# A change to a kernel

A Trainium2 kernel in raw Bass. Each change is traced through the code before it is run; then its result is given, and at the end why.

## The inputs

From the reference program:

~~~python
D_MODEL = 1024
BATCH = 1
SEQ = 256
DEPTH = 1
HEAD_DIM = 64
SWA_Q_HEADS = 8
SWA_KV_HEADS = 2
SWA_GROUP = SWA_Q_HEADS // SWA_KV_HEADS
WINDOW = 128
FOX_HEADS = 4
MLA_HEADS = 4
MLA_Q_RANK = 256
MLA_KV_RANK = 128
MLA_NOPE_DIM = 64
MLA_ROPE_DIM = 32
MLA_V_DIM = 64
ROPE_THETA = 10000.0
REL_BUCKETS = 32
REL_MAX_DIST = 128
D_FF = 2816
CONV_WIDTH = 3
Q_BLOCK = 128
EPS = 1e-6
NEG_INF = -1e30
SWA_WIDTH = SWA_Q_HEADS * HEAD_DIM
FOX_WIDTH = FOX_HEADS * HEAD_DIM
MLA_WIDTH = MLA_HEADS * MLA_V_DIM
MIX_WIDTH = SWA_WIDTH + FOX_WIDTH + MLA_WIDTH
SWA_COLS = (SWA_Q_HEADS + 2 * SWA_KV_HEADS) * HEAD_DIM
FOX_COLS = 3 * FOX_HEADS * HEAD_DIM + FOX_HEADS
MLA_COLS = MLA_Q_RANK + MLA_KV_RANK + MLA_ROPE_DIM
IN_COLS = SWA_COLS + FOX_COLS + MLA_COLS
MLA_QK_DIM = MLA_NOPE_DIM + MLA_ROPE_DIM
GLA_HEADS = 4
GLA_DK = 64
GLA_DV = 128
GLA_KEY_W = GLA_HEADS * GLA_DK
GLA_VAL_W = GLA_HEADS * GLA_DV
GLA_GATE_RANK = 16
GLA_GATE_NORMALIZER = 16.0
GLA_CHUNK = 64
def setup_inputs(seed=0):
    out = dict(first_inputs(seed))
    for name, value in second_inputs(seed + 1).items():
        if name != "x":
            out[name + "_2"] = value
    return out
def setup_inputs(seed=0):
    import zlib
    import numpy as np
    out = dict(_drawn_inputs(seed))
    spreads = {}
    factors = {'swa_sinks': 3.383,
     'b_alpha_2': 4.084,
     'gla_norm_g_2': 3.243,
     'pool_scale_2': 3.422,
     'b_router_group_2': 17.685,
     'b_router_expert_2': 27.131,
     'norm2_g_2': 2.881}
    for name, (base, spread) in spreads.items():
        noise = np.random.default_rng([zlib.crc32(name.encode()), seed]).standard_normal(out[name].shape)
        drawn = base * np.exp(spread * noise) if base else spread * noise
        out[name] = __import__('jax').numpy.asarray(drawn.astype(out[name].dtype))
    for name, factor in factors.items():
        out[name] = (out[name] * factor).astype(out[name].dtype)
    return out
~~~

## The kernel

This version passes the check below. Parts that the changes do not touch are left out, as marked.

~~~python
import math
from contextlib import ExitStack
import numpy as np
import concourse.bass as bass
from concourse import mybir
from concourse.alu_op_type import AluOpType as ALU
P = 128
S = 256
TT = S // P
D = 1024
KD = D // P
HD = 64
SWA_HEADS, SWA_KV, FOX_HEADS, MLA_HEADS = 8, 2, 4, 4
# ... lines 14 to 17 left out
MLA_QK = NOPE + ROPE
# ... lines 19 to 23 left out
FF_TILES = D_FF // P
# ... lines 25 to 34 left out
EXPERTS = GROUPS * PER_GROUP
# ... lines 36 to 38 left out
CH = 32
# ... lines 40 to 43 left out
HALF_K = KD // 2
NORM_PARTS = (2, 4, 2, 2, 2, 2, 2, 2, 2, 8, 2, 1, 1)
WHOLE = (2, 3, 4)
FINAL = 11
# ... lines 48 to 64 left out
LEFT = D // 2
# ... lines 66 to 101 left out
class Chain:
    def __init__(self, engine, sem):
        self.engine, self.sem, self.n, self.extra = engine, sem, 0, 0
    def mark(self, instruction):
        instruction.then_inc(self.sem, 1)
        self.n += 1
    def sync(self):
        self.engine.wait_ge(self.sem, self.n + self.extra)
# ... lines 110 to 112 left out
def build(nc, x_in, units_in, const_in, vec_in, rows_in, small_in, bias_in, out):
# ... lines 114 to 116 left out
    MUL, ADD, SUB, MAX, MIN, EQ, GT = ALU.mult, ALU.add, ALU.subtract, ALU.max, ALU.min, ALU.is_equal, ALU.is_gt
    ds = bass.ds
    mm = nc.tensor.matmul
    ctx = ExitStack()
    with ctx:
        def sb(name, shape, dt=fp32):
            return ctx.enter_context(nc.sbuf_tensor(name, shape, dt))
        def sem(name):
# ... lines 125 to 128 left out
        with nc.sbuf_tensor("rows", [P, RC.size], fp32) as rows:
# ... lines 130 to 134 left out
        X = sb("X", [P, TT, D])
        with nc.sbuf_tensor("HN", [P, TT, D], fp32) as HN:
            pass
        third_high = sb("third_high", [P, UNIT], f32r)
        with nc.sbuf_tensor("HT", [P, KD, S], fp32) as HT:
            pass
        XW = sb("xw", [P, 2, KD, CH])
# ... lines 142 to 145 left out
        rstd = sb("rstd", [P, len(NORM_PARTS), 8])
# ... lines 147 to 153 left out
        psum = ctx.enter_context(nc.psum_tensor("psum", [P, 8, 512], fp32))
        with nc.sbuf_tensor("arena", [P, ARENA], fp32) as arena:
# ... lines 156 to 187 left out
        def r_(name):
            return rows[:, RC[name]]
        def s_(name):
            return small[:, SC[name]]
        ident, ones, tri, stri, btri = c_("ident"), c_("ones"), c_("tri"), c_("stri"), c_("btri")
# ... lines 193 to 267 left out
        with nc.sbuf_tensor("tables_ahead", [P, A.at], fp32):
            with nc.sbuf_tensor("slot_onehot", [P, TT, SLOTS], f32r) as PGR:
# ... lines 270 to 276 left out
        TW = A.tile((MORE + 1) * 2 * EXPERTS)
# ... lines 278 to 280 left out
        x_loaded, const_loaded, vec_loaded, rows_loaded, small_loaded = map(
            sem, ("x_loaded", "const_loaded", "vec_loaded", "rows_loaded", "small_loaded"))
        ident_loaded, second_loaded = sem("ident_loaded"), sem("second_loaded")
        unit_loaded = [sem(f"unit_loaded{i}") for i in range(RING)]
        unit_used = sem("unit_used")
        squares_summed, eps_added, rstd_ready = map(sem, ("squares_summed", "eps_added", "rstd_ready"))
        hn_dve, hn_act, tr_done, ht_dve, ht_act = map(sem, ("hn_dve", "hn_act", "tr_done", "ht_dve", "ht_act"))
        x_ready, y_done, t2_ready = sem("x_ready"), sem("y_done"), sem("t2_ready")
        half_done = sem("half_done")
        bias_loaded = sem("bias_loaded")
        evac_dve, evac_act = sem("evac_dve"), sem("evac_act")
        lat_hn, lat_tr, lat_ct, lat_up, q_split, qk_rot, qk_tr, qmt_sb, kmt_sb = map(
            sem, ("lat_hn", "lat_tr", "lat_ct", "lat_up", "q_split", "qk_rot", "qk_tr", "qmt_sb", "kmt_sb"))
        fz_ready, flog_ready, flf_ready, ft_sb, fq_sb, fk_sb, fox_pads = map(
            sem, ("fz_ready", "flog_ready", "flf_ready", "ft_sb", "fq_sb", "fk_sb", "fox_pads"))
        group_tr, gt_dve, gt_act = map(sem, ("group_tr", "gt_dve", "gt_act"))
        s_done, s_read, mx_ready, exp_done, pt_done, pt_sb, pv_done, o_sb = map(
            sem, ("s_done", "s_read", "mx_ready", "exp_done", "pt_done", "pt_sb", "pv_done", "o_sb"))
        hi_ready, lo_ready, ht_hi, ht_lo, af_parts = map(sem, ("hi_ready", "lo_ready", "ht_hi", "ht_lo", "af_parts"))
        tap_last, gate_conv, gelu_done, act_ready = map(
            sem, ("tap_last", "gate_conv", "gelu_done", "act_ready"))
        al_done, al_sb, z_done, z_abs, z_log, la_ready, bc_done, exps_done = map(
            sem, ("al_done", "al_sb", "z_done", "z_abs", "z_log", "la_ready", "bc_done", "exps_done"))
        rank_hi, rank_lo, ot_hi, ot_lo, yp_hi, yp_lo = map(
            sem, ("rank_hi", "rank_lo", "ot_hi", "ot_lo", "yp_hi", "yp_lo"))
        g_dve, g_act, kend_tr, kend_sb, v_sb, st_done, st_sb, inc_done, states_ready, o_done, ohn_ready = map(
            sem, ("g_dve", "g_act", "kend_tr", "kend_sb", "v_sb", "st_done", "st_sb", "inc_done",
                  "states_ready", "o_done", "ohn_ready"))
        merged_hi, merged_lo = sem("merged_hi"), sem("merged_lo")
        ot_tr, ot_sb, pool_in, pool_sums, pm_ready, pool_done, yp_sb, merged = map(
            sem, ("ot_tr", "ot_sb", "pool_in", "pool_sums", "pm_ready", "pool_done", "yp_sb", "merged"))
        lg_done, top_in, top_exp, m_ready, rank_done, pg_ready = map(
            sem, ("lg_done", "top_in", "top_exp", "m_ready", "rank_done", "pg_ready"))
        last_product = sem("last_product")
        total_ready, tasks_ready = sem("total_ready"), sem("tasks_ready")
        xs_done, xs_dve, xs_act = map(sem, ("xs_done", "xs_dve", "xs_act"))
        hn_hi, hn_lo = sem("hn_hi"), sem("hn_lo")
        table_in, table_done, table_sb = map(sem, ("table_in", "table_done", "table_sb"))
        pad_zero, starts_ready, xw_ready, sums_sb, folded, silu_done, ae_ready = map(
            sem, ("pad_zero", "starts_ready", "xw_ready", "sums_sb", "folded", "silu_done", "ae_ready"))
        y_hi, y_lo, scattered = map(sem, ("y_hi", "y_lo", "scattered"))
# ... lines 322 to 331 stand in the diff
        slots = [ring[:, k, :] for k in range(RING)]
        slot_loaded = list(unit_loaded)
        loaded_ahead = [len(range(k, U_EXP, RING)) for k in range(RING)]
        expert_slots = [(U_EXP + k) % RING for k in range(RING)] + list(range(RING, DEEP))
        slots += [more_units[:, k, :] for k in range(DEEP - RING - 2)] + [hn_space, rows_space]
        slot_loaded += [ident_loaded, vec_loaded, bias_loaded, const_loaded, small_loaded, rows_loaded]
        loaded_ahead += [1] * (DEEP - RING)
        def unit(engine, n, i=0):
            if n < U_EXP:
                engine.wait_ge(unit_loaded[n % RING], 16 * (n // RING + 1) + 16 * i)
                return ring[:, n % RING, :]
            at = expert_slots[(n - U_EXP) % DEEP]
            engine.wait_ge(slot_loaded[at], 16 * (loaded_ahead[at] + (n - U_EXP) // DEEP + 1) + 16 * i)
            return slots[at]
        def splits(n):
            return n - U_FFN + 1
        def gate_of(e):
            return U_EXP if e == 0 else U_EXP - 1 + 3 * e
        def down_of(e):
            return UNITS - 1 if e == EXPERTS - 1 else U_EXP + 4 + 3 * e
# ... lines 352 to 355 left out
        def split_hi(act, n, i=0):
            w = unit(act, n, i)
            if slot_free_at(n) is not None:
                act.wait_ge(unit_used, i * RING + slot_free_at(n))
            nc.scalar.activation(parts_slot(n)[0], w, ACT.Copy).then_inc(hi_ready, 1)
# ... lines 361 to 371 left out
        def _(sp):
            sp.dma_start(X[:, 0, :], x_in[:, 0, :]).then_inc(x_loaded, 16)
            sp.dma_start(X[:, 1, :], x_in[:, 1, :]).then_inc(second_loaded, 16)
            sp.dma_start(vec[:, :], vec_in).then_inc(vec_loaded, 16)
            for n in range(RING):
                sp.dma_start(ring[:, n, :], units_in[n]).then_inc(unit_loaded[n], 16)
                if n == 1:
                    sp.dma_start(rows[:, :], rows_in.to_broadcast([P, RC.size])).then_inc(rows_loaded, 16)
                    sp.dma_start(bias, bias_in).then_inc(bias_loaded, 16)
                if n == 3:
                    sp.dma_start(const[:, P:], const_in[:, P:]).then_inc(const_loaded, 16)
                    sp.dma_start(small[:, :], small_in).then_inc(small_loaded, 16)
            rounds = (U_EXP - RING) // RING
            with sp.Fori(0, rounds) as i:
                for k in range(RING):
                    sp.wait_ge(unit_used, i * RING + (k + 1))
                    sp.dma_start(ring[:, k, :], units_in[ds(i * RING + (RING + k), 1)]
                                 .rearrange("a p n -> p (a n)")).then_inc(unit_loaded[k], 16)
            for n in range(RING + rounds * RING, U_EXP):
                sp.wait_ge(unit_used, n - RING + 1)
                sp.dma_start(ring[:, n % RING, :], units_in[n]).then_inc(unit_loaded[n % RING], 16)
            for k in range(DEEP):
                at = expert_slots[k]
                if k < RING:
                    sp.wait_ge(unit_used, U_EXP + k - RING + 1)
                if k == DEEP - 1:
                    sp.wait_ge(xs_done, 8)
                sp.dma_start(slots[at], units_in[U_EXP + k]).then_inc(slot_loaded[at], 16)
            with sp.Fori(0, (UNITS - U_EXP) // DEEP - 1) as i:
                for k in range(DEEP):
                    at = expert_slots[k]
                    sp.wait_ge(unit_used, i * DEEP + (U_EXP + k + 1))
                    sp.dma_start(slots[at], units_in[ds(i * DEEP + (U_EXP + DEEP + k), 1)]
                                 .rearrange("a p n -> p (a n)")).then_inc(slot_loaded[at], 16)
            sp.wait_ge(total_ready, 1)
            total = sp.value_load(totali[0:1, 0:1], min_val=0, max_val=TASKS)
            with sp.If(total > 0):
                sp.wait_ge(tasks_ready, 1)
                with sp.Fori(0, total) as t:
                    sp.wait_ge(unit_used, t + UNITS)
                    for k in range(3):
                        u = sp.value_load(taski[0:1, ds(t + k * TASKS, 1)], min_val=0, max_val=UNITS - 1)
                        sp.dma_start(ring[:, k, :], units_in[ds(u, 1)]
# ... lines 415 to 423 stand in the diff
        def _(pe):
            busy_with = HT[:, :, :].rearrange("p a b -> p (a b)")
            def stay_busy(count, bank=0, data=busy_with, n=512):
                for _ in range(count):
                    mm(psum[:, bank, 0:n], ident, data[:, 0:n], start=True, stop=True)
            def transposes(stage):
                for tt in range(TT):
# ... lines 431 to 436 left out
                    src = X if stage == 4 else HN
                    for b in range(KD // 2):
                        for k in range(2):
                            at = k * S + tt * P
                            last = nc.tensor.transpose(psum[:, b, at:at + P],
                                                       src[:, tt, (2 * b + k) * P:(2 * b + k + 1) * P], ident)
# ... lines 443 to 447 left out
            def feature_quarter(bank, w, q, first=False):
                half = q // 2
                for k in range(4 * (q % 2), 4 * (q % 2) + 4):
                    if first and half == 0 and k % 2 == 0:
                        ht_ready(0, k)
                    last = mm(psum[:, bank, half * S:half * S + S], w[:, k * FF_CHUNK + half * P:k * FF_CHUNK + half * P + P],
                              HT[:, k, :], start=k == 0, stop=k == KD - 1)
                return last
            def token_quarter(bank, w, q, n=256):
                tt = q // 2
                for k in range(4 * (q % 2), 4 * (q % 2) + 4):
                    last = mm(psum[:, bank, tt * S:tt * S + n], HT[:, k, tt * P:(tt + 1) * P],
                              w[:, k * FF_CHUNK:k * FF_CHUNK + n], start=k == 0, stop=k == KD - 1)
                return last
            def key_value_unit(bank, w):
                for q in range(2):
                    feature_quarter(bank, w, q, first=True)
                for tt in range(TT):
                    for k in range(KD):
                        last = mm(psum[:, bank, S + tt * P:S + (tt + 1) * P], HT[:, k, tt * P:(tt + 1) * P],
                                  w[:, k * FF_CHUNK + P:k * FF_CHUNK + 2 * P], start=k == 0, stop=k == KD - 1)
                return last
            def rows_out(n0, count, lhs, ready=None):
                for j in range(count):
                    if ready is not None:
                        pe.wait_ge(ready, max(j + 1, 2))
                    w = unit(pe, n0 + j)
                    for kk in range(2):
                        for tt in range(TT):
                            for n in range(2):
                                last = mm(psum[:, 4 + 2 * tt + n, :], lhs[:, 2 * j + kk, tt * P:(tt + 1) * P],
# ... lines 479 to 483 left out
            stay_busy(3, 4, X[:, 0, :], 256)
            transposes(0)
            def logits(s):
                if s >= 2:
                    pe.wait_ge(s_read, s - 1)
                for qb in range(TT):
# ... lines 490 to 500 left out
                    last = mm(o, l, r, start=True, stop=True)
# ... lines 502 to 510 left out
            def values(s):
# ... lines 512 to 524 left out
                mm(o[:, HD:P], PT[:, s % 2, 2, :], v[1], start=False, stop=True).then_inc(pv_done, 1)
# ... lines 526 to 537 left out
            key_value_unit(4, unit(pe, U_PROJ)).then_inc(unit_used, 1)
# ... lines 539 to 599 left out
            mm(psum[:, 7, :], CKT[:, 0:P], s_("ukv"), start=True, stop=True).then_inc(lat_up, 1)
# ... lines 601 to 608 left out
            mm(psum[:, 4, :], CKT[:, P:S], s_("ukv"), start=True, stop=True).then_inc(lat_up, 1)
# ... lines 610 to 877 left out
            for tt in range(TT):
                for k in range(KD):
                    if tt == 0 and k % 2 == 0:
                        ht_ready(4, k)
                    last = mm(psum[:, 4, tt * NR:(tt + 1) * NR], HT[:, k, tt * P:(tt + 1) * P], wr[:, k, :],
# ... lines 883 to 887 left out
            mm(psum[:, 5, 2 * EXPERTS:4 * EXPERTS], ones, both, start=True, stop=True)
            mm(psum[:, 5, 0:2 * EXPERTS], stri, both, start=True, stop=True).then_inc(rank_done, 1)
# ... lines 890 to 892 left out
            for g in range(8):
# ... lines 894 to 897 left out
                for bank, m, slots in gathered(g):
                    for tt in range(TT):
                        for part in (HNH, HNL):
                            last = mm(bank, part[:, tt, m * P:(m + 1) * P], PGR[:, tt, slots],
                                      start=tt == 0 and part is HNH, stop=tt == TT - 1 and part is HNL)
                last.then_inc(xs_done, 1)
            def expert_up(x, w, ks):
                for k in ks:
                    a, r = k % HALF_K * 2 * D_EXP, CH * (k % QUADS)
                    last = mm(psum[r:r + CH, 0, :], x[:, k, :], w[:, a:a + 2 * D_EXP], start=k < QUADS,
                              stop=k >= KD - QUADS)
                return last
            def expert_fold():
                for b in range(4):
                    last = mm(psum[:, 1, b * CH:(b + 1) * CH], TS[:, b * P:(b + 1) * P], c_("fold"), start=True,
                              stop=True)
                return last
            def expert_down(w, banks=(2, 2), at=0, size=512):
                for n in range(2):
                    for f in range(2):
                        a, r = f * D + n * 512 + at, (2 * n + f) * CH
                        last = mm(psum[r:r + CH, banks[n], 0:size], AE[:, f, :], w[:, a:a + size], start=True, stop=True)
                return last
            def scatter(par, tt, bank, first=False, final=False, columns=slice(0, 512)):
                for part in range(2):
                    for n in range(2):
                        rows_of = slice(n * HD, (n + 1) * HD)
                        last = mm(psum[:, bank + n, columns], W[rows_of, par, tt * P:(tt + 1) * P],
                                  YH[rows_of, par, part * 512 + columns.start:part * 512 + columns.stop],
                                  start=first and part == 0, stop=final and part == 1)
                return last
            def table(bank, at):
                for tt in range(TT):
                    for a in range(TOP_K):
                        last = mm(psum[:, bank, at:at + 2 * EXPERTS], RH[:, tt, a, :], RW[:, tt, a, :],
                                  start=tt == 0 and a == 0, stop=tt == TT - 1 and a == TOP_K - 1)
                return last
            def experts(e, i=0):
                x = XW[:, (e + 1) % 2]
                pe.wait_ge(xw_ready, i * TURN + (e + 2))
                pe.wait_ge(sums_sb, i * TURN + (e + 1))
                for g in range(2):
                    expert_up(x, unit(pe, gate_of(e + 1) + g, i), range(g * HALF_K, (g + 1) * HALF_K)
                              ).then_inc(unit_used, 1)
                if e == 0:
                    pe.wait_ge(table_sb, 1)
                w = unit(pe, down_of(e), i)
                pe.wait_ge(ae_ready, i * TURN + (e + 1))
                if e >= 1:
                    pe.wait_ge(y_lo, i * TURN + e)
                expert_down(w).then_inc(unit_used, 1)
                if e >= 1:
                    for tt in range(TT):
                        last = scatter((e - 1) % 2, tt, 4 + 2 * tt, first=e == 1)
                    last.then_inc(scattered, 1)
                pe.wait_ge(sums_sb, i * TURN + (e + 2))
                expert_fold().then_inc(folded, 1)
            pe.wait_ge(xs_act, 4)
            pe.wait_ge(xw_ready, 1)
            for g in range(2):
                expert_up(XW[:, 0], unit(pe, U_EXP + g), range(g * HALF_K, (g + 1) * HALF_K)).then_inc(unit_used, 1)
            pe.wait_ge(table_in, 1)
            pe.wait_ge(xs_dve, 3)
            pe.wait_ge(xs_act, 5)
            table(3, 0).then_inc(table_done, 1)
            pe.wait_ge(sums_sb, 1)
            expert_fold().then_inc(folded, 1)
            for e in range(4):
                experts(e)
# ... lines 967 to 975 stand in the diff
                expert_down(w, (n, n), n * 256, 256).then_inc(last_down, 1)
            pe.wait_ge(y_lo, EXPERTS - 1)
            for tt in range(TT):
                last = scatter((last_e - 1) % 2, tt, 4 + 2 * tt)
            last.then_inc(scattered, 1)
            for n in range(2):
                pe.wait_ge(last_lo, n + 2)
                for tt in range(TT):
                    last = scatter(last_e % 2, tt, 4 + 2 * tt, final=n == 1, columns=slice(n * 256, (n + 1) * 256))
                    if n == 1:
                        last.then_inc(y_done, 1)
            pe.nop().then_inc(unit_used, 1)
            pe.wait_ge(total_ready, 1)
            total = pe.value_load(totali[0:1, 0:1], min_val=0, max_val=TASKS)
            with pe.If(total > 0):
                for c in range(1, MORE + 1):
                    pe.wait_ge(more_in, c)
                    table(1, 2 * P).then_inc(more_table, 1)
                with pe.Fori(0, total) as t:
                    pe.wait_ge(more_loaded, t * 48 + 48)
                    pe.wait_ge(more_xw, t + 1)
                    for g in range(2):
                        last = expert_up(XWT, ring[:, g, :], range(g * HALF_K, (g + 1) * HALF_K))
                    last.then_inc(more_up, 1)
                    pe.wait_ge(tasks_ready, 1)
                    pe.wait_ge(more_sums, t + 1)
                    expert_fold().then_inc(more_fold, 1)
                    pe.wait_ge(more_ae, t + 1)
# ... lines 1004 to 1011 stand in the diff
        def _(act):
            step = Chain(act, act_steps)
            def mean_squares(event, parts, ready=None):
                assert len(parts) == NORM_PARTS[event]
                at = D
                for n, part in enumerate(parts):
                    if ready is not None:
                        act.wait_ge(x_ready, ready + n)
                    if event == 0:
                        act.wait_ge((x_loaded, second_loaded)[n], 16)
                    size = part.free_size()
                    if at + size > D:
                        if event + n > 0:
                            act.wait_ge(squares_summed, parts_before(event) + n)
                        at = 0
                    nc.scalar.activation(junk[:, at:at + size], part, ACT.Square, scale=size ** -0.5,
                                         accum_out=ms[:, event, n:n + 1]).then_inc(squares_summed, 1)
                    at += size
            def norm(event, ready=None):
                mean_squares(event, [X[:, tt, :] for tt in range(TT)], ready)
                scale_right(event)
            def scale_right(event):
                act.wait_ge(rstd_ready, roots_before(event) + 2)
                right = slice(LEFT, D)
                nc.scalar.activation(HN[:, 1, right], X[:, 1, right], ACT.Copy, scale=rstd[:, event, 1:2]).then_inc(hn_act, 1)
            def branch_squares(event, tt):
                act.wait_ge(squares_summed, parts_before(event) + tt)
                nc.scalar.activation(junk[:, :], psum[:, 4 + 2 * tt:6 + 2 * tt, :].rearrange("p a b -> p (a b)"), ACT.Square,
                                     scale=D ** -0.5, accum_out=ms[:, event, tt:tt + 1]).then_inc(squares_summed, 1)
            def take_transposes(stage, gain):
                for b in (1, 3):
# ... lines 1043 to 1045 left out
                    else:
                        for k in range(2):
                            last = nc.scalar.activation(HT[:, 2 * b + k, :], psum[:, b, k * S:(k + 1) * S], ACT.Copy,
                                                        scale=v_(gain, 2 * b + k))
                    last.then_inc(ht_act, 1)
            def copy(out_, in_):
                return nc.scalar.activation(out_, in_, ACT.Copy)
            act.dma_start(ident, const_in[:, CC["ident"]]).then_inc(ident_loaded, 16)
# ... lines 1054 to 1067 left out
            def group_squares(event, groups):
                act.wait_ge(o_sb, groups)
                mean_squares(event, [O[:, tt, GROUP_SPANS[event]] for tt in range(TT)])
            def group_scale(event):
                act.wait_ge(rstd_ready, roots_before(event + 1))
                nc.scalar.activation(HN[:, 1, GROUP_SPANS[event]], O[:, 1, GROUP_SPANS[event]], ACT.Copy,
                                     scale=rstd[:, event, 1:2]).then_inc(hn_act, 1)
            def group_gain(k, bank, half):
                return nc.scalar.activation(MIXT[:, k, :], psum[:, bank, half * S:(half + 1) * S], ACT.Copy,
                                            scale=v_("group", k))
# ... lines 1078 to 1091 left out
            mean_squares(1, [*(proj_bank(6)[:, tt, :] for tt in range(TT)), *(CK[:, tt, 0:P] for tt in range(TT))])
            act.wait_ge(fz_ready, 1)
            step(nc.scalar.activation(fexp, fabs, ACT.Exp, scale=-1.0))
# ... lines 1095 to 1152 left out
            def high_tokens(stage, gain):
                for b in range(KD // 2):
                    act.wait_ge(tr_done, 4 * (stage - (stage >= 2)) + b + 1)
                    for k in range(2):
                        last = nc.scalar.activation(HTH[:, 2 * b + k, :], psum[:, b, k * S:(k + 1) * S], ACT.Copy,
                                                    scale=v_(gain, 2 * b + k))
# ... lines 1159 to 1181 left out
            def taps(c, used):
# ... lines 1183 to 1185 left out
                for g in range(2):
                    for f in range(2):
                        at = 2 * c + g * FF_TILES + f
                        last = nc.scalar.activation(
                            U[:, c % 2, 2 * g + f, :], psum[:, 2 * (c % 2) + g, f * S:(f + 1) * S], ACT.Identity,
                            bias=vec[:, cb + at:cb + at + 1],
                            scale=vec[:, c0 + 2 * 2 * FF_TILES + at:c0 + 2 * 2 * FF_TILES + at + 1])
# ... lines 1193 to 1257 left out
            for dst, first in ((SG, 8), (SP, 12)):
                for j in range(4):
                    split_hi(act, U_GLA + first + j + 2)
                    act.wait_ge(unit_used, U_GLA + first + j + 1)
# ... lines 1262 to 1278 left out
            mean_squares(10, [X[:, tt, :] for tt in range(TT)], 5)
            take_transposes(4, None)
            for tt in range(TT):
                act.wait_ge(rstd_ready, roots_before(10) + tt + 1)
                nc.scalar.activation(HNH[:, tt, :], X[:, tt, :], ACT.Copy, scale=rstd[:, 10, tt:tt + 1]
# ... lines 1284 to 1288 left out
            act.wait_ge(squares_summed, parts_before(FINAL))
            step(nc.scalar.activation(junk[:, 0:1], v_("norm2", 0), ACT.Silu))
            def take_gathered(g):
                act.wait_ge(xs_done, g + 1)
                for bank, m, slots in gathered(g):
                    last = nc.scalar.activation(XS[:, m, slots], bank, ACT.Copy, scale=v_("norm2", m))
# ... lines 1295 to 1299 left out
            copy(XW[:, 0], XS[:, :, 0:CH]).then_inc(xw_ready, 1)
# ... lines 1301 to 1304 left out
            def take_window(e, i=0):
                at = act.value_load(starti[0:1, ds(i * TURN + e, 1)], min_val=0, max_val=SLOTS)
                window(XW[:, e % 2], at).then_inc(xw_ready, 1)
            def sums(e, i=0):
                act.wait_ge(unit_used, i * DEEP + (gate_of(e) + 2))
                if e >= 1:
                    act.wait_ge(folded, i * TURN + e)
                copy(TS, psum[:, 0, :]).then_inc(sums_sb, 1)
            def gate_silu():
                return nc.scalar.activation(SL, psum[:, 1, 0:2 * CH].rearrange("p (f n) -> p f n", f=2), ACT.Silu)
            def silu(e, i=0):
                act.wait_ge(folded, i * TURN + (e + 1))
                if e >= 1:
                    act.wait_ge(ae_ready, i * TURN + e)
                gate_silu().then_inc(silu_done, 1)
            def high_results(par, weight):
                return nc.scalar.activation(YH[:, par, 0:512], psum[:, 2, :], ACT.Copy, scale=TW[:, ds(weight, 1)])
            def results(e, i=0):
                if e == 0:
                    act.wait_ge(table_sb, 1)
                act.wait_ge(unit_used, i * DEEP + (down_of(e) + 1))
                if e >= 2:
                    act.wait_ge(scattered, i * TURN + (e - 1))
                high_results(e % 2, i * TURN + (EXPERTS + e)).then_inc(y_hi, 1)
            def experts(e, i=0):
                sums(e + 1, i)
                results(e, i)
                if e < EXPERTS - 2:
                    take_window(e + 2, i)
                silu(e + 1, i)
            act.wait_ge(pad_zero, 1)
            act.wait_ge(xs_dve, 3)
            act.wait_ge(xs_act, 5)
            act.wait_ge(starts_ready, 1)
            take_window(1)
            sums(0)
            silu(0)
            for e in range(4):
                experts(e)
# ... lines 1344 to 1351 stand in the diff
                nc.scalar.activation(YH[:, (EXPERTS - 1) % 2, n * 256:(n + 1) * 256], psum[:, n, 0:256], ACT.Copy,
                                     scale=TW[:, 2 * EXPERTS - 1:2 * EXPERTS]).then_inc(last_hi, 1)
            act.wait_ge(total_ready, 1)
            total = act.value_load(totali[0:1, 0:1], min_val=0, max_val=TASKS)
            with act.If(total > 0):
                act.wait_ge(tasks_ready, 1)
                act.wait_ge(more_table_sb, MORE)
                with act.Fori(0, total) as t:
                    at = act.value_load(taski[0:1, ds(t + 3 * TASKS, 1)], min_val=0, max_val=SLOTS)
                    column = act.value_load(taski[0:1, ds(t + 4 * TASKS, 1)], min_val=0,
                                            max_val=(2 * MORE + 1) * EXPERTS - 1)
                    window(XWT, at).then_inc(more_xw, 1)
                    act.wait_ge(more_up, t + 1)
                    copy(TS, psum[:, 0, :]).then_inc(more_sums, 1)
                    act.wait_ge(more_fold, t + 1)
# ... lines 1367 to 1380 stand in the diff
            pool.wait_ge(pool_steps, 1)
            steps = 1
            def inverse_roots(event):
                n = NORM_PARTS[event] // roots_of(event)
                for k in range(roots_of(event)):
                    pool.wait_ge(eps_added, roots_before(event) + k + 1)
                    nc.gpsimd.tensor_tensor(rstd[:, event, k * n:(k + 1) * n], mse[:, event, k * n:(k + 1) * n],
                                            neghalf[:, 0:n], ALU.pow).then_inc(rstd_ready, 1)
            for event in range(7):
                inverse_roots(event)
            def activations(c, i=0):
                pool.wait_ge(gelu_done, i * 2 + (c + 1))
                pool.wait_ge(up_conv, i * 2 + (c + 1))
                up = U[:, c % 2, 2:4, :]
                nc.gpsimd.tensor_tensor(AF[:, c % 2], G[:, c % 2], up, MUL).then_inc(af_parts, 1)
                nc.gpsimd.tensor_tensor(AFH[:, c % 2], G[:, c % 2], up, MUL).then_inc(af_parts, 1)
                pool.wait_ge(af_parts, i * 4 + 2 * (c + 1))
                nc.gpsimd.tensor_tensor(AFL[:, c % 2], AF[:, c % 2], AFH[:, c % 2].bitcast(fp32), SUB
                                        ).then_inc(act_ready, 1)
# ... lines 1400 to 1407 left out
            for n, (dst, src, g) in enumerate(((PA, UP, 0), (PB, PA, 1), (PA, PB, 2), (PB, PA, 3))):
                shift = 1 << n
                last = nc.gpsimd.tensor_tensor(dst[:, g:, t0:], src[:, g:, t0:], src[:, g:, t0 - shift:PAD + S - shift],
                                               ADD)
# ... lines 1412 to 1421 left out
        def _(dve):
            step = Chain(dve, dve_steps)
            V_ = nc.vector
            tt_op, ts_op, stt = V_.tensor_tensor, V_.tensor_scalar, V_.scalar_tensor_tensor
            def add_eps(event):
                n = NORM_PARTS[event] // roots_of(event)
                for a in range(0, NORM_PARTS[event], n):
                    dve.wait_ge(squares_summed, parts_before(event) + a + n)
                    ts_op(mse[:, event, a:a + n], ms[:, event, a:a + n], EPS, None, ADD).then_inc(eps_added, 1)
            def roots_ready(event, n=None):
                dve.wait_ge(rstd_ready, roots_before(event) + (n or roots_of(event)))
            def add_eps_of(event, tt):
                dve.wait_ge(squares_summed, parts_before(event) + tt + 1)
                ts_op(mse[:, event, tt:tt + 1], ms[:, event, tt:tt + 1], EPS, None, ADD).then_inc(eps_added, 1)
            def scale(event, tt, columns=slice(0, D)):
                roots_ready(event, tt + 1)
                ts_op(HN[:, tt, columns], X[:, tt, columns], rstd[:, event, tt:tt + 1], None, MUL).then_inc(hn_dve, 1)
# ... lines 1439 to 1448 left out
            def branch_part(event, row, tt):
                roots_ready(event, tt + 1)
                stt(T2[:, tt, :], psum[:, 4 + 2 * tt:6 + 2 * tt, :].rearrange("p a b -> p (a b)"),
                    rstd[:, event, tt:tt + 1], r_(row), MUL, MUL).then_inc(t2_ready, 1)
            def add_part(event, tt):
                dve.wait_ge(t2_ready, 2 * (event == 7) + tt + 1)
                tt_op(X[:, tt, :], X[:, tt, :], T2[:, tt, :], ADD).then_inc(x_ready, 1)
# ... lines 1456 to 1481 left out
            def maxima(s):
# ... lines 1483 to 1491 left out
                scale = MLA_QK ** -0.5 if SWA_HEADS <= s < SWA_HEADS + MLA_HEADS else HD ** -0.5
                stt(b[:, 1:P + S + 1], psum[:, s % 2, 0:P + S], scale, bias[:, s, :] if s < SWA_HEADS else causal,
                    MUL, ADD).then_inc(s_read, 1)
                dve.wait_ge(s_read, s + 1)
                V_.tensor_reduce(nmax[:, s, 0:1], b[:, 0:P + 1], AX.X, MAX, negate=True)
                V_.tensor_reduce(nmax[:, s, 1:2], b[:, P + 1:P + S + 2], AX.X, MAX, negate=True).then_inc(mx_ready, 1)
# ... lines 1498 to 1522 left out
            stt(fabs, fz, -1.0, fz, MUL, MAX).then_inc(fz_ready, 1)
# ... lines 1524 to 1532 left out
            stt(FE[:, :, 0:P:32], fz, 0.0, flog, MIN, SUB).then_inc(flf_ready, 1)
# ... lines 1534 to 1676 left out
            stt(zabs, z2, -1.0, z2, MUL, MAX).then_inc(z_abs, 1)
# ... lines 1678 to 1752 left out
            def merge(j, hf):
# ... lines 1754 to 1757 left out
                tt_op(HT[:, m:m + 2, :], T1a, T1b, ADD).then_inc(merged, 1)
# ... lines 1759 to 1821 left out
            tt_op(M, OH1, OH2, ADD).then_inc(m_ready, 1)
# ... lines 1823 to 1847 left out
            for tt in range(TT):
                last = stt(PGR[:, tt, :], iota, d2[:, tt:tt + 1], PGR[:, tt, :].bitcast(fp32), EQ, ADD)
            last.then_inc(pg_ready, 1)
            V_.tensor_copy(starti[:, :], START).then_inc(starts_ready, 1)
            for a, (oh, rank, weight) in enumerate(((OH1, r1, w1), (OH2, r2, w2))):
                step(tt_op(PR, oh, RN, MUL))
                step(V_.tensor_reduce(rank, PR, AX.X, ADD))
# ... lines 1855 to 1873 left out
            def count_passes():
                step(tt_op(by_pass(MF), cnt_j, pass_of, GT))
                step(V_.tensor_reduce(total_f, MF, AX.X, ADD))
                V_.tensor_copy(totali[:, :], total_f).then_inc(total_ready, 1)
            def list_passes():
                step.mark(V_.memset(onesrow, 1.0))
                step(tt_op(by_pass(MS), start_j, pass_of, ADD))
                step(V_.tensor_tensor_scan(MC, onesrow, MF, 0.0, MUL, ADD))
                step(tt_op(MB, MC, MF, SUB))
                half = TASKS // 2
                for h in range(2):
# ... lines 1885 to 1887 left out
                    for k, v in enumerate((c_("expert_of"), c_("pass_of"), MS)):
                        step(tt_op(TMUL, TOH, v.unsqueeze(1).to_broadcast(shape), MUL))
                        step(V_.tensor_reduce(LIST[:, k, at], TMUL, AX.X, ADD))
                expert, first_slot = LIST[:, 0, :], LIST[:, 1, :]
                step(ts_op(TASK[:, 0, :], expert, 0.0, U_EXP - 1.0, EQ, ADD))
                step(stt(TASK[:, 0, :], expert, 3.0, TASK[:, 0, :], MUL, ADD))
                step(ts_op(TASK[:, 1, :], TASK[:, 0, :], 1.0, None, ADD))
                step(ts_op(TASK[:, 2, :], expert, EXPERTS - 1.0, -2.0, EQ, MUL))
                step(stt(TASK[:, 2, :], expert, 3.0, TASK[:, 2, :], MUL, ADD))
                step(ts_op(TASK[:, 2, :], TASK[:, 2, :], U_EXP + 4.0, None, ADD))
                step(V_.tensor_copy(TASK[:, 3, :], LIST[:, 2, :]))
                step(stt(TASK[:, 4, :], first_slot, 2.0 * EXPERTS / CH, expert, MUL, ADD))
# ... lines 1900 to 1902 left out
            def low_results(par, column):
                return stt(YH[:, par, 512:], psum[:, 2, :], TW[:, ds(column + EXPERTS, 1)],
                           YH[:, par, 0:512].bitcast(fp32), MUL, SUB)
            def results(e, i=0):
                if e >= 2:
                    dve.wait_ge(scattered, i * TURN + (e - 1))
                tokens_of(e % 2, i * TURN + e)
                dve.wait_ge(y_hi, i * TURN + (e + 1))
                low_results(e % 2, i * TURN + e).then_inc(y_lo, 1)
            def gated():
                return tt_op(AE, SL, psum[:, 1, 2 * CH:4 * CH].rearrange("p (f n) -> p f n", f=2), MUL)
            def activations(e, i=0):
                dve.wait_ge(silu_done, i * TURN + (e + 1))
                if e >= 1:
                    dve.wait_ge(unit_used, i * DEEP + (down_of(e - 1) + 1))
                gated().then_inc(ae_ready, 1)
            def experts(e, i=0):
                results(e, i)
                activations(e + 1, i)
            dve.wait_ge(xs_done, 8)
            dve.wait_ge(table_done, 1)
            V_.tensor_copy(TW[:, 0:2 * EXPERTS], psum[:, 3, 0:2 * EXPERTS]).then_inc(table_sb, 1)
            dve.wait_ge(table_sb, 1)
            activations(0)
            for e in range(4):
                experts(e)
            count_passes()
# ... lines 1930 to 1937 stand in the diff
                dve.wait_ge(last_hi, n + 2)
                y = YH[:, (EXPERTS - 1) % 2, :]
                stt(y[:, 512 + n * 256:512 + (n + 1) * 256], psum[:, n, 0:256], TW[:, 2 * EXPERTS - 1:2 * EXPERTS],
                    y[:, n * 256:(n + 1) * 256].bitcast(fp32), MUL, SUB).then_inc(last_lo, 1)
            dve.wait_ge(total_ready, 1)
            total = dve.value_load(totali[0:1, 0:1], min_val=0, max_val=TASKS)
            with dve.If(total > 0):
                dve.wait_ge(y_done, TT)
                list_passes()
                for c in range(1, MORE + 1):
# ... lines 1948 to 1951 left out
                    last.then_inc(more_in, 1)
                    dve.wait_ge(more_table, c)
                    V_.tensor_copy(TW[:, c * 2 * EXPERTS:(c + 1) * 2 * EXPERTS], psum[:, 1, 2 * P:2 * P + 2 * EXPERTS]
                                   ).then_inc(more_table_sb, 1)
                dve.wait_ge(more_table_sb, MORE)
                with dve.Fori(0, total) as t:
                    column = dve.value_load(taski[0:1, ds(t + 4 * TASKS, 1)], min_val=0,
                                            max_val=(2 * MORE + 1) * EXPERTS - 1)
                    tokens_of(0, column)
                    dve.wait_ge(more_silu, t + 1)
# ... lines 1962 to 1984 stand in the diff
    c[:, CC["ident"]] = i == j
    c[:, CC["tri"]] = i <= j
    c[:, CC["ones"]] = 1
    c[:, CC["stri"]] = i < j
    c[:, CC["btri"]] = (i <= j) & (i // GLA_CHUNK == j // GLA_CHUNK)
    q = np.arange(P)[:, None]
    c[:, CC["causal"]] = np.where(np.concatenate([j <= q, np.arange(S)[None] <= q + P], 1), 0, np.float32(NEG))
# ... lines 1992 to 2028 left out
def kernel(**inputs):
# ... lines 2030 to 2060 left out
    halves = pairs.reshape(EXPERTS, 2, HALF_K, P, 2 * D_EXP).transpose(1, 0, 3, 2, 4).reshape(2, EXPERTS, P, UNIT)
# ... lines 2062 to 2095 left out
~~~

## The check

Each version is built for the chip and then run in the instruction-level simulator with its race detector on. The run must end, and the outputs must be finite and agree with the reference within bounds. A version can fail by a data race, a semaphore race, a deadlock, NaN or inf, wrong values, a read of memory that it has not written, or a refusal by the build. The simulator fills memory that was never written with NaN and refuses most reads of bytes that still belong to an earlier tile. The race detector takes semaphore waits and drains, with what follows from them, as order. Queue order serves between TensorE's matmuls and transposes, except in the row-tile case below; on another engine it does not order a compute instruction's write after an earlier compute instruction's read, whatever the distance. It also counts as data races, when nothing orders them, two engines on one PSUM bank and 32-partition quadrant, reads included; two matmuls from different row tiles of one tiling mode into one bank and quadrant; and two Pool instructions in which different Q7 cores both read or both write the same 16 partitions, the cores being counted from each operand's start partition. A wait on an engine's compute instruction covers its earlier compute instructions. Most reads of SBUF or PSUM bytes last written under another tensor's name are refused, padding included.

## Change 1, to the kernel above

~~~diff
--- before.py
+++ after.py
@@ -322,10 +322,10 @@
         more_loaded, more_xw, more_up, more_sums, more_fold, more_silu, more_ae, more_hi, more_lo, more_scattered = map(
             sem, ("more_loaded", "more_xw", "more_up", "more_sums", "more_fold", "more_silu", "more_ae", "more_hi",
                   "more_lo", "more_scattered"))
-        more_in, more_table, more_table_sb, more_added = map(
-            sem, ("more_in", "more_table", "more_table_sb", "more_added"))
+        more_in, more_table, more_table_sb = map(sem, ("more_in", "more_table", "more_table_sb"))
         last_down, last_hi, last_lo = sem("last_down"), sem("last_hi"), sem("last_lo")
-        final_rows, out_second, out_stored, final_x = map(sem, ("final_rows", "out_second", "out_stored", "final_x"))
+        more_done, last_rows, out_first, out_left, out_right, out_stored = map(
+            sem, ("more_done", "last_rows", "out_first", "out_left", "out_right", "out_stored"))
         up_conv, pool_zero = sem("up_conv"), sem("pool_zero")
         dve_steps, act_steps, pool_steps = sem("dve_steps"), sem("act_steps"), sem("pool_steps")
         block = ctx.enter_context(nc.Block())
@@ -415,9 +415,10 @@
                                      .rearrange("a p n -> p (a n)")).then_inc(more_loaded, 16)
                 sp.nop()
             sp.nop()
-            sp.wait_ge(final_rows, 2)
+            sp.wait_ge(out_first, 1)
             sp.dma_start(out[0], HN[:, 0, :]).then_inc(out_stored, 16)
-            sp.wait_ge(out_second, 1)
+            sp.wait_ge(out_left, 1)
+            sp.wait_ge(out_right, 1)
             sp.dma_start(out[1], HN[:, 1, :]).then_inc(out_stored, 16)
             sp.wait_ge(out_stored, 16 * TT)
         @block.tensor
@@ -967,9 +968,25 @@
             with pe.Fori(0, (EXPERTS - 8) // TURN) as i:
                 for e in range(4, 4 + TURN):
                     experts(e, i)
-            for e in range(EXPERTS - 4, EXPERTS - 1):
-                experts(e)
+            for tt in range(TT):
+                experts(EXPERTS - 4 + tt)
+                for n in range(2):
+                    mm(psum[:, 4 + 2 * tt + n, :], ident, X[:, tt, n * 512:(n + 1) * 512], start=False, stop=False)
             last_e = EXPERTS - 1
+            pe.wait_ge(xw_ready, EXPERTS)
+            pe.wait_ge(sums_sb, EXPERTS - 1)
+            for g in range(2):
+                expert_up(XW[:, last_e % 2], unit(pe, gate_of(last_e) + g), range(g * HALF_K, (g + 1) * HALF_K)
+                          ).then_inc(unit_used, 1)
+            pe.wait_ge(y_lo, EXPERTS - 2)
+            for tt in range(TT):
+                last = scatter((last_e - 2) % 2, tt, 4 + 2 * tt)
+            last.then_inc(scattered, 1)
+            pe.wait_ge(sums_sb, EXPERTS)
+            expert_fold().then_inc(folded, 1)
+            w = unit(pe, down_of(last_e - 1))
+            pe.wait_ge(ae_ready, EXPERTS - 1)
+            expert_down(w).then_inc(unit_used, 1)
             w = unit(pe, down_of(last_e))
             pe.wait_ge(ae_ready, EXPERTS)
             for n in range(2):
@@ -1004,8 +1021,8 @@
                     expert_down(ring[:, 2, :]).then_inc(unit_used, 1)
                     pe.wait_ge(more_lo, t + 1)
                     for tt in range(TT):
-                        scatter(0, tt, 2, first=True, final=True).then_inc(more_scattered, 1)
-                        pe.wait_ge(more_added, t * 2 + (tt + 1))
+                        last = scatter(0, tt, 4 + 2 * tt, final=True)
+                    last.then_inc(more_scattered, 1)
                 pe.nop()
             pe.nop()
         @block.scalar
@@ -1344,8 +1361,11 @@
             with act.Fori(0, (EXPERTS - 8) // TURN) as i:
                 for e in range(4, 4 + TURN):
                     experts(e, i)
-            for e in range(EXPERTS - 4, EXPERTS - 1):
+            for e in range(EXPERTS - 4, EXPERTS - 2):
                 experts(e)
+            sums(EXPERTS - 1)
+            silu(EXPERTS - 1)
+            results(EXPERTS - 2)
             act.wait_ge(scattered, EXPERTS - 2)
             for n in range(2):
                 act.wait_ge(last_down, n + 1)
@@ -1367,14 +1387,16 @@
                     gate_silu().then_inc(more_silu, 1)
                     act.wait_ge(unit_used, t + (UNITS + 1))
                     high_results(0, column + EXPERTS).then_inc(more_hi, 1)
+                act.wait_ge(more_done, 1)
                 act.nop()
             act.nop()
             for tt in range(TT):
-                act.wait_ge(final_x, tt + 1)
-                mean_squares(FINAL + tt, [X[:, tt, :]])
-            act.wait_ge(final_rows, 1)
+                act.wait_ge(y_done, tt + 1)
+                mean_squares(FINAL + tt, [psum[:, 4 + 2 * tt:6 + 2 * tt, :].rearrange("p a b -> p (a b)")])
+            act.wait_ge(last_rows, 1)
             act.wait_ge(rstd_ready, roots_before(FINAL + 2))
-            nc.scalar.activation(HN[:, 1, :], HN[:, 1, :], ACT.Copy, scale=rstd[:, FINAL + 1, 0:1]).then_inc(out_second, 1)
+            nc.scalar.activation(HN[:, 1, 0:LEFT], HN[:, 1, 0:LEFT], ACT.Copy, scale=rstd[:, FINAL + 1, 0:1]
+                                 ).then_inc(out_left, 1)
         @block.gpsimd
         def _(pool):
             nc.gpsimd.memset(neghalf[:, :], -0.5).then_inc(pool_steps, 1)
@@ -1930,8 +1952,10 @@
             with dve.Fori(0, (EXPERTS - 8) // TURN) as i:
                 for e in range(4, 4 + TURN):
                     experts(e, i)
-            for e in range(EXPERTS - 4, EXPERTS - 1):
+            for e in range(EXPERTS - 4, EXPERTS - 2):
                 experts(e)
+            activations(EXPERTS - 1)
+            results(EXPERTS - 2)
             dve.wait_ge(scattered, EXPERTS - 2)
             tokens_of((EXPERTS - 1) % 2, EXPERTS - 1)
             for n in range(2):
@@ -1962,23 +1986,20 @@
                     gated().then_inc(more_ae, 1)
                     dve.wait_ge(more_hi, t + 1)
                     low_results(0, column).then_inc(more_lo, 1)
-                    for tt in range(TT):
-                        dve.wait_ge(more_scattered, t * 2 + (tt + 1))
-                        tt_op(X[:, tt, :], X[:, tt, :], psum[:, 2:4, :].rearrange("p a b -> p (a b)"), ADD
-                              ).then_inc(more_added, 1)
-                    dve.wait_ge(more_added, t * 2 + 2)
+                    dve.wait_ge(more_scattered, t + 1)
+                dve.nop().then_inc(more_done, 1)
                 dve.nop()
             dve.nop()
-            for tt in range(TT):
-                dve.wait_ge(y_done, tt + 1)
-                tt_op(X[:, tt, :], X[:, tt, :], psum[:, 4 + 2 * tt:6 + 2 * tt, :].rearrange("p a b -> p (a b)"), ADD
-                      ).then_inc(final_x, 1)
+            dve.wait_ge(y_done, 2)
+            tt_op(HN[:, 1, 0:LEFT], psum[:, 6, :], r_("final")[:, 0:LEFT], MUL).then_inc(last_rows, 1)
             add_eps(FINAL)
-            dve.wait_ge(final_x, 2)
-            tt_op(HN[:, 1, :], X[:, 1, :], r_("final"), MUL).then_inc(final_rows, 1)
+            roots_ready(FINAL)
+            stt(HN[:, 0, :], psum[:, 4:6, :].rearrange("p a b -> p (a b)"), rstd[:, FINAL, 0:1], r_("final"), MUL, MUL
+                ).then_inc(out_first, 1)
             add_eps(FINAL + 1)
-            roots_ready(FINAL)
-            stt(HN[:, 0, :], X[:, 0, :], rstd[:, FINAL, 0:1], r_("final"), MUL, MUL).then_inc(final_rows, 1)
+            roots_ready(FINAL + 1)
+            stt(HN[:, 1, LEFT:], psum[:, 7, :], rstd[:, FINAL + 1, 0:1], r_("final")[:, LEFT:], MUL, MUL
+                ).then_inc(out_right, 1)
 def constants():
     c = np.zeros((P, CC.size), np.float32)
     i, j = np.arange(P)[:, None], np.arange(P)[None, :]
~~~

### Trace

1. The hunks, in order.
 - Semaphores: `more_added`, `final_rows`, `out_second`, `final_x` go; `more_done`, `last_rows`, `out_first`, `out_left`, `out_right` come.
 - SP: waits before the two output stores.
 - PE tail: `ident`×`X` matmuls into banks 4 to 7, with the last two experts written out in a new order.
 - PE overflow loop: scatter now goes to banks 4 to 7, with one increment of `more_scattered` per trip.
 - ACT tail: `sums`, `silu`, `results` reordered.
 - ACT end: `more_done` wait, squares read from PSUM, left half of HN row 1 scaled.
 - DVE tail: `activations` before `results`.
 - DVE end: adds into X removed, and the final products read banks 4 to 7.

2. Are the unit indices of the unrolled tail right? Write E for EXPERTS. `experts(E-3)` does up E-2, down E-3, scatter E-4, fold E-2. The new lines do up E-1, scatter E-3 (`(last_e - 2) % 2`), fold E-1, down E-2, and then the kept lines do down E-1. `gate_of(E-1)` = U_EXP-4+3E, its partner is one more, and `down_of(E-2)` = U_EXP-2+3E is the third. `unit_used` is therefore raised in unit order, as `sums` and `results` count it.

3. Can that tail wait in a circle? PE waits `y_lo` E-2, which DVE gives in `results(E-3)` inside `experts(E-3)`. ACT `sums(E-1)` needs both gate units and `folded` E-1, both already issued by PE, and gives `sums_sb` E, on which PE folds to `folded` E. ACT `silu(E-1)` needs that and `ae_ready` E-1. PE's down E-2 needs only `ae_ready` E-1 from DVE's `experts(E-3)`. DVE `activations(E-1)` waits `silu_done` E and down E-2. ACT and DVE `results(E-2)` need `scattered` E-3, which PE raises with its scatter of E-3. Every wait has an earlier supplier.

4. Are the buffers reused safely there? Down E-2 writes bank 2 after `y_lo` E-2, so both readers of the E-3 result have finished. Fold E-1 writes bank 1 after `sums_sb` E. ACT issues that copy after `silu(E-2)`, but DVE also reads bank 1 in `gated` for E-2. The fold comes after `y_lo` E-2, which DVE issues before `activations(E-2)`, so that wait alone does not cover `gated`. The cover must come from ACT: the copy that gives `sums_sb` E waits only `folded` E-1, and the preceding `silu(E-2)` waits `ae_ready` E-2, which is the `gated` of E-3. PE's `pe.wait_ge(ae_ready, EXPERTS - 1)` stands after the fold, not before it.

5. Question from step 4: does anything else put `gated` of E-2 before fold E-1? In `experts(e)` PE waits `ae_ready` e+1 and then issues fold e+1, which overwrites the bank-1 data of e, read by the `gated` of e. Index e in `ae_ready` counts e+1, so there the fold of E-1 would follow `ae_ready` E-1. The new order moves the fold ahead of that wait. ACT's `sums(E-1)` precedes its `results(E-2)`, so no later wait helps. DVE's `activations(E-2)` waits `silu_done` E-1 and down E-3, and PE's fold never waits on its result. Hence PE may write bank 1 (columns 0 to 127) while DVE reads columns 64 to 127 of it. That is an unordered write against a read on all quadrants.

6. Does the X matmul accumulate correctly? Banks 4 to 7 were started by the scatter of expert 0 (`first=e == 1`), so with `start=False` the written bits are set and X is added. The matmul writes all 128 partitions of one bank from K = 128, while the scatters use 64-row tiles, another tiling mode. X is complete since the stage 4 transposes and is no longer written. This closes.

7. The overflow loop: scatter adds onto banks 4 to 7, whose bits stay set. DVE waits `more_scattered` t+1 each trip, for t = 0 up to total-1, and its final nop follows that wait, so `more_done` = 1 covers every scatter. ACT waits for it in the same branch. The next `YH` write waits `unit_used` of a later PE down, which covers the scatter. The order closes.

8. The final reads. ACT runs `mean_squares(FINAL + tt, [psum[:, 4 + 2 * tt:6 + 2 * tt, :]...])`, so for tt = 1 it reads banks 6 and 7 after `y_done` 2 and its own `squares_summed`. DVE runs `tt_op(HN[:, 1, 0:LEFT], psum[:, 6, :], ...)` after `dve.wait_ge(y_done, 2)` alone. Does a wait separate the two reads of bank 6? ACT waits `last_rows` only after both squares, and DVE waits `squares_summed` only after this product. Neither orders the other. The Trainium skill's PSUM page says that a ScalarE read and a VectorE read of one bank and quadrant collide. The check counts reads too.

9. The other final reads are ordered. DVE reads banks 4 and 5 after `roots_ready(FINAL)`, behind ACT's first squares, and bank 7 after `roots_ready(FINAL + 1)`. ACT scales the left half after `last_rows`. SP waits `out_left` and `out_right`, which covers both halves. Each DVE instruction has one PSUM input, as the skill's PSUM page allows.

10. Forecast: two unordered PSUM pairs stand. The fold of E-1 against `gated` of E-2 on bank 1 comes earlier. The ACT and DVE reads of bank 6 follow at the end, with no wait between them on any schedule. The arithmetic and the semaphore counts otherwise hold, so a data race is the expected report.

Verdict before the run: it fails with a data race (chance of passing: 6 in 100).

### Result

The version failed with a data race.

~~~text
PsumBankConflict: PSUM bank conflict (core 0): PE WRITE(psum) and the earlier DVE READ(psum) both use PSUM bank 1, partitions 0-31, and nothing orders them: the earlier instruction is DVE instruction #557 and engine PE is only synchronized with DVE instructions through #556.
Prior Instruction I-5846 : DVE TensorTensor wait:S[unit_used]>=161 out=[dt.float32@arena_set+9289:[[22528, 128], [1, 64]]] in=[dt.float32@arena_set+9225:[[22528, 128], [1, 64]], dt.float32@psum_set+576:[[4096, 128], [1, 64]]] op=AluOpType.mult  update:S[ae_ready]++1
Current Instruction I-3498 :  PE Matmult wait:S[sums_sb]>=32 out=[dt.float32@psum_set+512:[[4096, 128], [1, 32]]] in=[dt.float32@const_set+2112:[[2274, 128], [1, 32]], dt.float32@arena_set+8713:[[22528, 128], [1, 128]]] start_tensor_calc=True stop_tensor_calc=True tile_size=(128, 128) tile_position=(0, 0) 
~~~

## Trying a fix

Step 5 found this: the PE write waiting `sums_sb` 32 is fold E-1, and DVE #557, updating `ae_ready`, is the `gated` of E-2; PE is synchronized only through #556. Hoisting the `ae_ready` wait closes it. Step 8's bank 6 pair needs `last_rows` before ACT's second squares.

~~~diff
--- before.py
+++ after.py
@@ -984,7 +984,7 @@
             last.then_inc(scattered, 1)
             pe.wait_ge(sums_sb, EXPERTS)
+            pe.wait_ge(ae_ready, EXPERTS - 1)
             expert_fold().then_inc(folded, 1)
             w = unit(pe, down_of(last_e - 1))
-            pe.wait_ge(ae_ready, EXPERTS - 1)
             expert_down(w).then_inc(unit_used, 1)
             w = unit(pe, down_of(last_e))
@@ -1393,6 +1393,7 @@
             for tt in range(TT):
                 act.wait_ge(y_done, tt + 1)
+                if tt == 1:
+                    act.wait_ge(last_rows, 1)
                 mean_squares(FINAL + tt, [psum[:, 4 + 2 * tt:6 + 2 * tt, :].rearrange("p a b -> p (a b)")])
-            act.wait_ge(last_rows, 1)
             act.wait_ge(rstd_ready, roots_before(FINAL + 2))
             nc.scalar.activation(HN[:, 1, 0:LEFT], HN[:, 1, 0:LEFT], ACT.Copy, scale=rstd[:, FINAL + 1, 0:1]
~~~

`ae_ready` E-1 comes from `activations(E-2)`, which needs only `silu_done` E-1 and down E-3, both supplied before fold E-1, so the hoisted wait cannot close a circle. `last_rows` needs only `y_done` 2, and DVE sends it before waiting on any final squares. The product then precedes ACT's reads of banks 6 and 7. No count or space changes. A fault in the overflow branch or in left-out lines is the remaining risk, and it looks small. Chance of passing: 87 in 100.

The patched version passed the check.

The pass confirms that the two hoisted waits together leave no fault that the check reports; it was not run on a chip. Both cure by real order. Only the first message was seen, so the `last_rows` hunk is not proven alone. It puts DVE's product before ACT's second squares. The opposite order, with that product after `add_eps(FINAL + 1)`, was not run; it needs ACT's `last_rows` wait back behind both squares, or the two engines wait on each other. Reading 32 as EXPERTS rests on a left-out value.

## Why change 1 failed

PE may overwrite a PSUM bank and quadrant only when it is ordered behind the other engine's last read there. In `experts(e)`, `pe.wait_ge(ae_ready, i * TURN + (e + 1))` stood ahead of `expert_fold()` and gave that order. The Trainium skill's PSUM page says such an overlap on one bank and quadrant raises an error and spoils the read; an earlier fold would also feed the product the wrong expert.

The trace in hindsight. The forecast was right. Step 5 decided it.

False words:
- Step 3, "which PE raises with its scatter of E-3": `results(E-2)` waits `scattered` E-3, which the scatter of E-4 in `experts(E-3)` raises; the scatter of E-3 raises it to E-2.
- Step 3, "needs only `ae_ready` E-1": `unit(pe, ...)` also waits for the slot's load.
- Step 4, "waits only `folded` E-1": `sums` also waits `unit_used`.

None of these changes the finding. Step 8's pair, the ACT and DVE reads of bank 6, is ordered in the patched version, though no run reported it. Step 6 leans partly on left-out lines for X.

To carry over. When a loop body is unrolled by hand and its matmuls reordered, check for each moved PSUM write that a wait covering the other engine's last use of that bank and quadrant still stands ahead of it.
